# Two-block transformer kernel: pacing of the top-k steps against the expert row gathers, and a new order for the late output-projection halves and conv taps in the second block

A Trainium2 kernel in Tile, reviewed for correctness before it was run.

## The reference

~~~python
import jax, jax.numpy as jnp
from jax import lax
import numpy as np
import math
D_MODEL = 2048
BATCH = 1
SEQ = 256
DEPTH = 1
D_CONV = D_MODEL // 2
CONV_WIDTH = 3
N_HEADS = 16
N_KV_HEADS = 4
HEAD_DIM = 64
D_ATTN = N_HEADS * HEAD_DIM
D_KV = N_KV_HEADS * HEAD_DIM
WINDOW = 128
BLOCK = 128
ROPE_THETA = 10000.0
N_BRANCH = 2
D_FF = 5632
EPS = 1e-6
SPLIT_SIZES = (D_CONV, D_CONV, D_CONV, D_ATTN, D_KV, D_KV, D_MODEL, D_MODEL)
SPLIT_POINTS = tuple(int(p) for p in np.cumsum(SPLIT_SIZES)[:-1])
D_IN_PROJ = int(sum(SPLIT_SIZES))
def rmsnorm(x, g):
    xf = x.astype(jnp.float32)
    y = xf * lax.rsqrt(jnp.mean(xf * xf, axis=-1, keepdims=True) + EPS)
    return (y * g.astype(jnp.float32)).astype(x.dtype)
def centred_dwconv3(x, w):
    xp = jnp.pad(x, ((0, 0), (1, 1), (0, 0)))
    return xp[:, :-2] * w[0] + xp[:, 1:-1] * w[1] + xp[:, 2:] * w[2]
def rope(x, seq_len):
    half = HEAD_DIM // 2
    inv_freq = ROPE_THETA ** (-jnp.arange(0, half, dtype=jnp.float32) / half)
    ang = jnp.arange(seq_len, dtype=jnp.float32)[:, None] * inv_freq[None, :]
    cos = jnp.cos(ang)[None, :, None, :]
    sin = jnp.sin(ang)[None, :, None, :]
    xf = x.astype(jnp.float32)
    x1, x2 = xf[..., :half], xf[..., half:]
    out = jnp.concatenate([x1 * cos - x2 * sin, x2 * cos + x1 * sin], axis=-1)
    return out.astype(x.dtype)
def banded_window_attention(q, k, v, sink):
    b, s = q.shape[0], q.shape[1]
    nb = s // BLOCK
    grp = N_HEADS // N_KV_HEADS
    qb = q.reshape(b, nb, BLOCK, N_KV_HEADS, grp, HEAD_DIM)
    pad = ((0, 0), (BLOCK, BLOCK), (0, 0), (0, 0))
    kp = jnp.pad(k, pad).reshape(b, nb + 2, BLOCK, N_KV_HEADS, HEAD_DIM)
    vp = jnp.pad(v, pad).reshape(b, nb + 2, BLOCK, N_KV_HEADS, HEAD_DIM)
    kb = jnp.concatenate([kp[:, :-2], kp[:, 1:-1], kp[:, 2:]], axis=2)
    vb = jnp.concatenate([vp[:, :-2], vp[:, 1:-1], vp[:, 2:]], axis=2)
    scale = HEAD_DIM ** -0.5
    scores = jnp.einsum('bnqkgd,bnskd->bnkgqs', qb, kb).astype(jnp.float32) * scale
    blk = jnp.arange(nb)[:, None, None]
    qpos = blk * BLOCK + jnp.arange(BLOCK)[None, :, None]
    kpos = (blk - 1) * BLOCK + jnp.arange(3 * BLOCK)[None, None, :]
    mask = (jnp.abs(kpos - qpos) <= WINDOW) & (kpos >= 0) & (kpos < s)
    scores = jnp.where(mask[None, :, None, None], scores, -jnp.inf)
    sk = sink.astype(jnp.float32).reshape(1, 1, N_KV_HEADS, grp, 1)
    m = jnp.maximum(jnp.max(scores, axis=-1), sk)
    p = jnp.exp(scores - m[..., None])
    denom = jnp.sum(p, axis=-1) + jnp.exp(sk - m)
    p = (p / denom[..., None]).astype(v.dtype)
    out = jnp.einsum('bnkgqs,bnskd->bnqkgd', p, vb)
    return out.reshape(b, s, N_HEADS, HEAD_DIM)
def first_inputs(seed: int = 0) -> dict:
    key = jax.random.key(seed)
    ks = jax.random.split(key, 16)
    f32 = jnp.float32
    def nrm(k, shape, fan_in):
        return jax.random.normal(k, shape, f32) * (fan_in ** -0.5)
    x = jax.random.normal(ks[0], (BATCH, SEQ, D_MODEL), f32)
    return {
        "x": x,
        "norm_mix_g": 1.0 + 0.02 * jax.random.normal(ks[1], (DEPTH, D_MODEL), f32),
        "w_in": nrm(ks[2], (DEPTH, D_MODEL, D_IN_PROJ), D_MODEL),
        "b_gate": 0.02 * jax.random.normal(ks[3], (DEPTH, N_BRANCH * D_MODEL), f32),
        "conv_a_w": nrm(ks[4], (DEPTH, CONV_WIDTH, D_CONV), CONV_WIDTH),
        "w_out_a": nrm(ks[5], (DEPTH, D_CONV, D_MODEL), D_CONV),
        "sink_logits": 0.5 * jax.random.normal(ks[6], (DEPTH, N_HEADS), f32),
        "w_o_attn": nrm(ks[7], (DEPTH, D_ATTN, D_MODEL), D_ATTN),
        "w_mix_out": nrm(ks[8], (DEPTH, D_MODEL, D_MODEL), D_MODEL),
        "norm_ffn_g": 1.0 + 0.02 * jax.random.normal(ks[9], (DEPTH, D_MODEL), f32),
        "ffn_w_up": nrm(ks[10], (DEPTH, D_MODEL, 2 * D_FF), D_MODEL),
        "ffn_conv_w": nrm(ks[11], (DEPTH, CONV_WIDTH, 2 * D_FF), CONV_WIDTH),
        "ffn_conv_b": 0.02 * jax.random.normal(ks[12], (DEPTH, 2 * D_FF), f32),
        "ffn_w_down": nrm(ks[13], (DEPTH, D_FF, D_MODEL), D_FF),
        "norm_final_g": 1.0 + 0.02 * jax.random.normal(ks[14], (D_MODEL,), f32),
    }
def first_block(x, norm_mix_g, w_in, b_gate, conv_a_w, w_out_a, sink_logits, w_o_attn,
              w_mix_out, norm_ffn_g, ffn_w_up, ffn_conv_w, ffn_conv_b, ffn_w_down,
              norm_final_g):
    b, s, _ = x.shape
    h = x
    for l in range(DEPTH):
        u = rmsnorm(h, norm_mix_g[l])
        z = u @ w_in[l]
        b_a, c_a, v_a, q, k, v, gl_a, gl_b = jnp.split(z, SPLIT_POINTS, axis=-1)
        y_a = (b_a * centred_dwconv3(c_a * v_a, conv_a_w[l])) @ w_out_a[l]
        q = rope(q.reshape(b, s, N_HEADS, HEAD_DIM), s)
        k = rope(k.reshape(b, s, N_KV_HEADS, HEAD_DIM), s)
        v = v.reshape(b, s, N_KV_HEADS, HEAD_DIM)
        att = banded_window_attention(q, k, v, sink_logits[l])
        y_b = att.reshape(b, s, D_ATTN) @ w_o_attn[l]
        g_a = jax.nn.sigmoid(gl_a + b_gate[l, :D_MODEL])
        g_b = jax.nn.sigmoid(gl_b + b_gate[l, D_MODEL:])
        h = h + (g_a * y_a + g_b * y_b) @ w_mix_out[l]
        u2 = rmsnorm(h, norm_ffn_g[l])
        up = centred_dwconv3(u2 @ ffn_w_up[l], ffn_conv_w[l]) + ffn_conv_b[l]
        a, gv = up[..., :D_FF], up[..., D_FF:]
        h = h + (jax.nn.silu(a) * gv) @ ffn_w_down[l]
    return rmsnorm(h, norm_final_g)
D_MIX = D_MODEL
CONV_CH = D_MIX // 2
N_Q_HEADS = (D_MIX - CONV_CH) // HEAD_DIM
N_KV_HEADS_2 = 2
GQA_GROUP = N_Q_HEADS // N_KV_HEADS_2
ATTN_CH = N_Q_HEADS * HEAD_DIM
KV_CH = N_KV_HEADS_2 * HEAD_DIM
IN_COLS = 2 * CONV_CH + ATTN_CH + 2 * KV_CH
CONV_K = 31
ROT_DIM = HEAD_DIM // 4
ROPE_THETA_2 = 500000.0
N_KEYS = 128
N_EXPERTS = N_KEYS * N_KEYS
PEER_HEADS = 8
PEER_KEY_DIM = 256
PEER_HALF = PEER_KEY_DIM // 2
PEER_TOPK = 16
PEER_CHUNK = 128
def rms_norm(x, g):
    xf = x.astype(jnp.float32)
    y = xf * lax.rsqrt(jnp.mean(xf * xf, axis=-1, keepdims=True) + EPS)
    return (y * g.astype(jnp.float32)).astype(x.dtype)
def layer_norm(x, g, b):
    xf = x.astype(jnp.float32)
    mu = jnp.mean(xf, axis=-1, keepdims=True)
    var = jnp.mean(jnp.square(xf - mu), axis=-1, keepdims=True)
    y = (xf - mu) * lax.rsqrt(var + EPS)
    return (y * g.astype(jnp.float32) + b.astype(jnp.float32)).astype(x.dtype)
def partial_rotary(t, cos, sin):
    half = ROT_DIM // 2
    r1 = t[..., :half]
    r2 = t[..., half:ROT_DIM]
    return jnp.concatenate([r1 * cos - r2 * sin, r2 * cos + r1 * sin, t[..., ROT_DIM:]], axis=-1)
def conv_group(u, conv_dw_w, conv_dw_b, conv_ln_g, conv_ln_b):
    a, gate = jnp.split(u, 2, axis=-1)
    h = a * jax.nn.sigmoid(gate)
    h = lax.conv_general_dilated(
        h, conv_dw_w[:, None, :].astype(h.dtype), window_strides=(1,),
        padding=[(CONV_K - 1, 0)], dimension_numbers=("NWC", "WIO", "NWC"),
        feature_group_count=CONV_CH) + conv_dw_b
    h = layer_norm(h, conv_ln_g, conv_ln_b)
    return jax.nn.silu(h)
def swa_group(q, k, v, positions, q_norm_g, k_norm_g, attn_sinks):
    B, S, _ = q.shape
    nb = S // BLOCK
    q = rms_norm(q.reshape(B, S, N_Q_HEADS, HEAD_DIM), q_norm_g)
    k = rms_norm(k.reshape(B, S, N_KV_HEADS_2, HEAD_DIM), k_norm_g)
    v = v.reshape(B, S, N_KV_HEADS_2, HEAD_DIM)
    inv_freq = ROPE_THETA_2 ** (-jnp.arange(0, ROT_DIM, 2, dtype=jnp.float32) / ROT_DIM)
    ang = positions.astype(jnp.float32)[..., None] * inv_freq
    cos = jnp.cos(ang)[:, :, None, :].astype(q.dtype)
    sin = jnp.sin(ang)[:, :, None, :].astype(q.dtype)
    q = partial_rotary(q, cos, sin)
    k = partial_rotary(k, cos, sin)
    qb = q.reshape(B, nb, BLOCK, N_KV_HEADS_2, GQA_GROUP, HEAD_DIM)
    pad = ((0, 0), (BLOCK, 0), (0, 0), (0, 0))
    kb = jnp.pad(k, pad).reshape(B, nb + 1, BLOCK, N_KV_HEADS_2, HEAD_DIM)
    vb = jnp.pad(v, pad).reshape(B, nb + 1, BLOCK, N_KV_HEADS_2, HEAD_DIM)
    k_band = jnp.concatenate([kb[:, :-1], kb[:, 1:]], axis=2)
    v_band = jnp.concatenate([vb[:, :-1], vb[:, 1:]], axis=2)
    scores = jnp.einsum("bnqhgd,bnshd->bnhgqs", qb, k_band).astype(jnp.float32)
    scores = scores * (1.0 / math.sqrt(HEAD_DIM))
    blk = jnp.arange(nb)[:, None, None]
    qpos = blk * BLOCK + jnp.arange(BLOCK)[None, :, None]
    kpos = (blk - 1) * BLOCK + jnp.arange(2 * BLOCK)[None, None, :]
    mask = (kpos <= qpos) & (qpos - kpos < WINDOW) & (kpos >= 0)
    scores = jnp.where(mask[None, :, None, None], scores, -1e30)
    sink = attn_sinks.astype(jnp.float32).reshape(1, 1, N_KV_HEADS_2, GQA_GROUP, 1, 1)
    m = jnp.maximum(jnp.max(scores, axis=-1, keepdims=True), sink)
    p = jnp.exp(scores - m)
    denom = jnp.sum(p, axis=-1, keepdims=True) + jnp.exp(sink - m)
    probs = (p / denom).astype(v.dtype)
    out = jnp.einsum("bnhgqs,bnshd->bnqhgd", probs, v_band)
    return out.reshape(B, S, ATTN_CH)
def peer(xn, peer_w_q, peer_sub_keys, peer_u, peer_v):
    B, S, D = xn.shape
    T = B * S
    xt = xn.reshape(T, D)
    qh = (xt @ peer_w_q).reshape(T, PEER_HEADS, 2, PEER_HALF)
    sub = jnp.einsum("thpc,hpnc->thpn", qh, peer_sub_keys).astype(jnp.float32)
    v1, i1 = lax.top_k(sub[:, :, 0], PEER_TOPK)
    v2, i2 = lax.top_k(sub[:, :, 1], PEER_TOPK)
    cand = (v1[..., :, None] + v2[..., None, :]).reshape(T, PEER_HEADS, PEER_TOPK * PEER_TOPK)
    vals, cidx = lax.top_k(cand, PEER_TOPK)
    e1 = jnp.take_along_axis(i1, cidx // PEER_TOPK, axis=-1)
    e2 = jnp.take_along_axis(i2, cidx % PEER_TOPK, axis=-1)
    experts = e1 * N_KEYS + e2
    gates = jax.nn.softmax(vals, axis=-1).astype(xn.dtype)
    nc = T // PEER_CHUNK
    def chunk_fn(args):
        xc, ec, gc = args
        u_sel = jnp.take(peer_u, ec, axis=0)
        h = jnp.einsum("cd,chkd->chk", xc, u_sel)
        a = jax.nn.gelu(h, approximate=False) * gc
        v_sel = jnp.take(peer_v, ec, axis=0)
        return jnp.einsum("chk,chkd->cd", a, v_sel)
    y = lax.map(chunk_fn, (xt.reshape(nc, PEER_CHUNK, D),
                           experts.reshape(nc, PEER_CHUNK, PEER_HEADS, PEER_TOPK),
                           gates.reshape(nc, PEER_CHUNK, PEER_HEADS, PEER_TOPK)))
    return y.reshape(B, S, D)
def second_inputs(seed: int = 0) -> dict:
    key = jax.random.key(seed)
    ks = jax.random.split(key, 20)
    f32 = jnp.float32
    nrm = lambda k, shape, s: jax.random.normal(k, shape, f32) * s
    positions = jnp.broadcast_to(jnp.arange(SEQ, dtype=jnp.int32)[None, :], (BATCH, SEQ))
    return {
        "x": nrm(ks[0], (BATCH, SEQ, D_MODEL), 1.0),
        "positions": positions,
        "norm1_g": 1.0 + nrm(ks[1], (D_MODEL,), 0.02),
        "w_in": nrm(ks[2], (D_MODEL, IN_COLS), D_MODEL ** -0.5),
        "b_in": nrm(ks[3], (IN_COLS,), 0.02),
        "conv_dw_w": nrm(ks[4], (CONV_K, CONV_CH), CONV_K ** -0.5),
        "conv_dw_b": nrm(ks[5], (CONV_CH,), 0.02),
        "conv_ln_g": 1.0 + nrm(ks[6], (CONV_CH,), 0.02),
        "conv_ln_b": nrm(ks[7], (CONV_CH,), 0.02),
        "q_norm_g": 1.0 + nrm(ks[8], (HEAD_DIM,), 0.02),
        "k_norm_g": 1.0 + nrm(ks[9], (HEAD_DIM,), 0.02),
        "attn_sinks": nrm(ks[10], (N_Q_HEADS,), 0.5),
        "w_out": nrm(ks[11], (D_MIX, D_MODEL), D_MIX ** -0.5),
        "norm2_g": 1.0 + nrm(ks[12], (D_MODEL,), 0.02),
        "peer_w_q": nrm(ks[13], (D_MODEL, PEER_HEADS * PEER_KEY_DIM), D_MODEL ** -0.5),
        "peer_sub_keys": nrm(ks[14], (PEER_HEADS, 2, N_KEYS, PEER_HALF), PEER_HALF ** -0.5),
        "peer_u": nrm(ks[15], (N_EXPERTS, D_MODEL), D_MODEL ** -0.5),
        "peer_v": nrm(ks[16], (N_EXPERTS, D_MODEL), PEER_HEADS ** -0.5),
    }
def second_block(x, positions, norm1_g, w_in, b_in, conv_dw_w, conv_dw_b, conv_ln_g, conv_ln_b,
              q_norm_g, k_norm_g, attn_sinks, w_out, norm2_g, peer_w_q, peer_sub_keys,
              peer_u, peer_v):
    for _ in range(DEPTH):
        xn = rms_norm(x, norm1_g)
        proj = xn @ w_in + b_in
        c0 = 2 * CONV_CH
        conv_in = proj[..., :c0]
        q = proj[..., c0:c0 + ATTN_CH]
        k = proj[..., c0 + ATTN_CH:c0 + ATTN_CH + KV_CH]
        v = proj[..., c0 + ATTN_CH + KV_CH:]
        conv_out = conv_group(conv_in, conv_dw_w, conv_dw_b, conv_ln_g, conv_ln_b)
        attn_out = swa_group(q, k, v, positions, q_norm_g, k_norm_g, attn_sinks)
        mixed = jnp.concatenate([conv_out, attn_out], axis=-1)
        x = x + mixed @ w_out
        x = x + peer(rms_norm(x, norm2_g), peer_w_q, peer_sub_keys, peer_u, peer_v)
    return x
def setup_inputs(seed=0):
    out = dict(first_inputs(seed))
    for name, value in second_inputs(seed + 1).items():
        if name != "x":
            out[name + "_2"] = value
    return out
def reference(
    x, norm_mix_g, w_in, b_gate, conv_a_w, w_out_a, sink_logits, w_o_attn, w_mix_out,
    norm_ffn_g, ffn_w_up, ffn_conv_w, ffn_conv_b, ffn_w_down, norm_final_g, positions_2,
    norm1_g_2, w_in_2, b_in_2, conv_dw_w_2, conv_dw_b_2, conv_ln_g_2, conv_ln_b_2, q_norm_g_2,
    k_norm_g_2, attn_sinks_2, w_out_2, norm2_g_2, peer_w_q_2, peer_sub_keys_2, peer_u_2,
    peer_v_2,
):
    x = first_block(
        x, norm_mix_g, w_in, b_gate, conv_a_w, w_out_a, sink_logits, w_o_attn, w_mix_out,
        norm_ffn_g, ffn_w_up, ffn_conv_w, ffn_conv_b, ffn_w_down, norm_final_g,
    )
    return second_block(
        x, positions_2, norm1_g_2, w_in_2, b_in_2, conv_dw_w_2, conv_dw_b_2, conv_ln_g_2,
        conv_ln_b_2, q_norm_g_2, k_norm_g_2, attn_sinks_2, w_out_2, norm2_g_2, peer_w_q_2,
        peer_sub_keys_2, peer_u_2, peer_v_2,
    )
_drawn_inputs = setup_inputs
def setup_inputs(seed=0):
    import zlib
    import numpy as np
    out = dict(_drawn_inputs(seed))
    spreads = {}
    factors = {'b_gate': 4.656,
     'sink_logits': 8.0,
     'norm1_g_2': 2.89,
     'conv_ln_g_2': 13.504,
     'conv_ln_b_2': 13.058,
     'q_norm_g_2': 7.602,
     'k_norm_g_2': 8.0,
     'attn_sinks_2': 164.902,
     'conv_dw_b_2': 6.001,
     'norm2_g_2': 5.788}
    for name, (base, spread) in spreads.items():
        noise = np.random.default_rng([zlib.crc32(name.encode()), seed]).standard_normal(out[name].shape)
        drawn = base * np.exp(spread * noise) if base else spread * noise
        out[name] = __import__('jax').numpy.asarray(drawn.astype(out[name].dtype))
    for name, factor in factors.items():
        out[name] = (out[name] * factor).astype(out[name].dtype)
    return out
~~~

## The kernel before

This version read memory that it had not written, or went out of bounds:

~~~text
RuntimeError: Attempt to read data for sbuf tensor ex_19400 (id: 2158) accessed memory that's uninitialized
~~~

Parts that the change does not touch are left out, as marked.

~~~python
from contextlib import ExitStack
import numpy as np
import concourse.bass as bass
import concourse.tile as tile
from concourse import mybir
from concourse._compat import with_exitstack
F32 = mybir.dt.float32
F32R = mybir.dt.float32r
BF16 = mybir.dt.bfloat16
I32 = mybir.dt.int32
U32 = mybir.dt.uint32
AF = mybir.ActivationFunctionType
OP = mybir.AluOpType
AX = mybir.AxisListType
PSUM = bass.MemoryType.PSUM
P = 128
T = 256
D = 2048
DC = D // P
EPS = 1e-6
DFF = 5632
NEXP = 16384
LAG = 3
NPE = 2
Q32 = ()
ER = 5
NSUB = 1
STEPS = ((0, 0),)
SEV = 5
UPC = ((0, 4), (4, 4), (8, 3))
TK = (2, 4, 6)
EG = (0, 0, 0, 2, 4, 6, 8, 8)
TKU = (2, 12, 22, 32, 42)
UL = 126
UB = (5, 4)
VPACE, UPACE, UR = False, True, 4
N32 = (6, 7)
VR, VB, VLAG = 6, 3, 2
TAPS = (15, 16, 8)
CF = 2
PRE, PREK = 4, 3
XPAD = 1792
VPAD = 2576
DVL = 16
LASTQ = 2
WL, SL = 4, 5
XLAG = 1
LE, LS = False, True
LATE = 1
GROUPS = [8, 8, 8, 8, 8, 4]
KC, FW = 4, 256
UC = 11
DU = UC * P
DV = 1472
TWO_PI = 2.0 * np.pi
C1 = 6.28125
C2 = float(np.float32(1.9340515136718750e-3))
C3 = TWO_PI - C1 - C2
def chunked(v):
    return np.ascontiguousarray(np.asarray(v).reshape(-1, P).T)
def tiles_of(w):
    k, n = w.shape
    a = w.reshape(k // (KC * P), KC, P, n // FW, FW)
    return np.ascontiguousarray(a.transpose(3, 0, 2, 1, 4)).reshape(-1, P, KC * FW)
def arrange(inp):
    a = {}
# ... lines 67 to 124 left out
    a["qkg_2"] = np.ascontiguousarray(np.stack([np.tile(qg, 2), np.tile(kg, 2)], axis=1))
# ... lines 126 to 132 left out
    wo = np.concatenate([wo[:1024], wo[1024:].reshape(16, 64, D)[order].reshape(1024, D)])
    a["w_out2"] = tiles_of(wo)
    vec("g1_2", inp["norm1_g_2"])
    vec("g2_2", inp["norm2_g_2"])
# ... lines 137 to 149 left out
def constants():
# ... lines 151 to 176 left out
    c["iota"] = np.tile(np.arange(P, dtype=f)[None], (P, 1))
    c["iotac"] = np.arange(P, dtype=f)[:, None]
    c["ident"] = np.eye(P, dtype=f)
    return c
@with_exitstack
def body(ctx: ExitStack, tc: tile.TileContext, a, out):
    nc = tc.nc
    V, S, G, PE = nc.vector, nc.scalar, nc.gpsimd, nc.tensor
    cp = ctx.enter_context(tc.tile_pool(name="cp", bufs=1))
    pp = ExitStack()
    pmm = pp.enter_context(tc.tile_pool(name="pmm", bufs=4, space=PSUM))
    psc = pp.enter_context(tc.tile_pool(name="psc", bufs=1, space=PSUM))
    ptp = pp.enter_context(tc.tile_pool(name="ptp", bufs=2, space=PSUM))
    dp = ctx.enter_context(tc.tile_pool(name="dp", bufs=1, space=bass.MemoryType.DRAM))
    pc = ExitStack()
    cc = pc.enter_context(tc.tile_pool(name="cc", bufs=1))
    pa = ExitStack()
    act = pa.enter_context(tc.tile_pool(name="act", bufs=1))
    p1 = ExitStack()
    def right(stack, name, bufs=1):
        return stack.enter_context(tc.tile_pool(name=name, bufs=bufs, side="right", reuse_waits="tile"))
# ... lines 198 to 201 left out
    p0 = ExitStack()
    tm = right(p0, "tm", 2)
    hT = rc.tile([P, DC, T], F32, name="hT")
    def const(name, dtype=F32, pool=rc):
        shape = list(a[name].shape)
        t = pool.tile(shape, dtype, name="c_" + name)
        nc.sync.dma_start(t, a[name])
        return t
    g_mix = const("g_mix")
    first = []
    for i in range(4):
        nc.sync.dma_start(hT[:, 4 * i:4 * i + 4], a["xT"][:, 4 * i:4 * i + 4])
        if i < PRE:
            raw0 = wp.tile([P, KC * FW], F32, tag="raw", name="wr", bufs=4)
            nc.sync.dma_start(raw0, a["w_kqv"][i])
            first.append(raw0)
    def row(name, n):
        t = rc.tile([P, n], F32, name="c_" + name)
        nc.sync.dma_start(t, a[name].to_broadcast([P, n]))
        return t
    onesD = rc.tile([P, P], F32, name="onesD")
    V.memset(onesD, 1.0 / D)
    def after(inst, other, wait=True):
        kind = mybir.DependencyClass.Sync if wait else mybir.DependencyClass.NoSync
        tc.add_manual_dep(inst.ins, other.ins.name,
# ... lines 227 to 230 left out
    eps = cp.tile([P, 1], F32, name="eps")
    warm = cp.tile([P, 1], F32, name="warm")
    V.memset(eps, EPS)
    def rstd_of(v, pool, preload=True, out=None, lean=False):
        n = v.shape[-1]
        s = pool.tile([P, 512], F32, name="rs_s", bufs=1)[:, :n]
# ... lines 237 to 239 left out
        if preload:
            after(ln, pre, False)
        r = pool.tile([P, 512], F32, name="rs_r", bufs=1)[:, :n]
        S.activation(r, s, AF.Exp, scale=-0.5)
        if lean:
            S.activation(s, r, AF.Square)
        else:
            V.tensor_tensor(s, r, r, OP.mult)
        V.scalar_tensor_tensor(s, s, -0.5, v, OP.mult, OP.mult)
        out = r if out is None else out
        V.scalar_tensor_tensor(out, s, 1.5, r, OP.add, OP.mult)
        return out
    def plus_eps(ps, pool, n=T, scale=1.0, lean=False):
        v = pool.tile([P, 512], F32, name="rs_v", bufs=1)[:, :n]
        if lean:
            S.activation(v, ps, AF.Identity, bias=eps, scale=scale)
        else:
            V.tensor_scalar(v, ps, scale, EPS, OP.mult, OP.add)
        return v
    class MeanSquare:
        def __init__(self, tag="sq0"):
            self.tot = tm.tile([P, 4, T], F32, tag=tag, name="sq_" + tag, bufs=2 if tag == "at_p" else 1)
        def feed(self, src, i, n=4, g=None):
            o = i * n % 4
            tot = self.tot[:, o:o + n]
            sq = tot if i * n < 4 else tm.tile([P, 4, T], F32, tag="at_p", name="sq")[:, :n]
            if g is None:
                S.activation(sq, src[:, n * i:n * i + n], AF.Square)
            else:
                for k in range(n):
                    c = n * i + k
                    S.activation(sq[:, k], src[:, c], AF.Square, scale=g[:, c:c + 1])
            if i * n >= 4:
                V.tensor_tensor(tot, tot, sq, OP.add)
        def end(self):
            ps = ptp.tile([P, 512], F32, tag="tp", name="ps_norm")
            for i in range(4):
                PE.matmul(ps[:, :T], onesD, self.tot[:, i], start=i == 0, stop=i == 3)
            return ps[:, :T]
    def mean_square(src, n=4):
        m = MeanSquare()
        for i in range(n):
            m.feed(src, i)
        return m.end()
    def slot(name, dtype=F32, n=8192):
        return bp.tile([P, n], dtype, tag="slot", name=name)
    def cut(t, o, *shape):
        n = int(np.prod(shape))
        v = t[:, o:o + n]
        return v.rearrange("p (a b) -> p a b", a=shape[0]) if len(shape) == 2 else v
    def tmp(name, tag, dtype=F32):
        return tm.tile([P, T], dtype, tag=tag, name=name)
    def prep(u, c, g):
        S.activation(u[:, c, 0:T], hT[:, c], AF.Copy, scale=g[:, c:c + 1])
        V.scalar_tensor_tensor(u[:, c, T:2 * T], hT[:, c], g[:, c:c + 1], u[:, c, 0:T].bitcast(F32),
                               OP.mult, OP.subtract)
    class Chunks:
        def __init__(self, name):
            self.a = act.tile([P, UC, 2 * T], F32R, tag="act_a", name=name + "_a")
            self.b = act.tile([P, DC - UC, 2 * T], F32R, tag="act_b", name=name + "_b")
        def __getitem__(self, i):
            c = i[1]
            t, c = (self.a, c) if c < UC else (self.b, c - UC)
            return t[:, c, i[2]]
    def actin(name):
        return Chunks(name)
    def kept(name, tag):
        return rk.tile([P, T], F32, tag=tag, name=name)
    def by_token(t, name):
        pt = ptp.tile([P, 512], F32, tag="tp", name="ps_bt")
        for tt in range(2):
            PE.transpose(pt[:, tt * P:(tt + 1) * P], t[:, tt * P:(tt + 1) * P], ident)
        k = rk.tile([P, 2], F32, name=name)
        V.tensor_copy(k, pt[:, :T].rearrange("p (a b) -> p a b", a=2)[:, :, 0])
        return k
    def twice(t):
        return t[:, None, :].to_broadcast([P, 2, T])
    def scaled(ps, rr, name):
        t = tm.tile([P, 512], F32, tag="td", name=name, bufs=3)
        V.tensor_tensor(t.rearrange("p (a b) -> p a b", a=2), ps.rearrange("p (a b) -> p a b", a=2),
                        twice(rr), OP.mult)
        return t
    low = []
    def wsplit(src, pool, n, nm, bufs, sb, size=None):
        if first:
            raw = first.pop(0)
        else:
            raw = pool.tile([P, size or n], F32, tag="raw", name=nm + "r", bufs=bufs)[:, :n]
            nc.sync.dma_start(raw, src)
        hi = pool.tile([P, size or n], F32R, tag="hi", name=nm + "h", bufs=sb)[:, :n]
        lo = pool.tile([P, size or n], F32R, tag="lo", name=nm + "l", bufs=sb)[:, :n]
        S.activation(hi, raw, AF.Copy)
        low.append(V.tensor_tensor(lo, raw, hi.bitcast(F32), OP.subtract))
        return hi, lo
    def wtile(name, i):
        return wsplit(a[name][i], wp, KC * FW, "w", 4, 3)
    def three(o, wh, wl, xh, xl, start, stop):
        PE.matmul(o, wh, xh, start=start, stop=False, skip_group_check=True)
        PE.matmul(o, wh, xl, start=False, stop=False, skip_group_check=True)
        return PE.matmul(o, wl, xh, start=False, stop=stop, skip_group_check=True)
    def gemm(w, x, c0, ps, n_f, first, last):
        hi, lo = w
        for j in range(n_f):
            for k in range(KC):
                s = slice(k * FW + j * P, k * FW + (j + 1) * P)
                three(ps[:, j * T:(j + 1) * T], hi[:, s], lo[:, s], x[:, c0 + k, 0:T], x[:, c0 + k, T:2 * T],
                      first and j == 0 and k == 0, last and j == n_f - 1 and k == KC - 1)
    def proj(name, i, x, kt=4, c0=0):
        ps = pmm.tile([P, 512], F32, tag="mm", name="ps_" + name)
        for k in range(kt):
            gemm(wtile(name, i * kt + k), x, c0 + KC * k, ps, 2, k == 0, k == kt - 1)
        return ps
    def proj32(name, i, x, g):
        ps = pmm.tile([P, 512], F32, tag="mm", name="ps_" + name)
        for kt in range(DC // KC):
            w = wp.tile([P, KC * FW], F32, tag="raw", name="w32", bufs=4)
            nc.sync.dma_start(w, a[name][i * (DC // KC) + kt])
            for k in range(KC):
                c = KC * kt + k
                S.activation(w[:, k * FW:(k + 1) * FW], w[:, k * FW:(k + 1) * FW], AF.Copy, scale=g[:, c:c + 1])
            for j in range(2):
                for k in range(KC):
                    c = KC * kt + k
                    PE.matmul(ps[:, j * T:(j + 1) * T], w[:, k * FW + j * P:k * FW + (j + 1) * P], x[:, c],
                              start=c == 0 and j == 0, stop=c == DC - 1 and j == 1, skip_group_check=True)
        return ps
    def gemm_tok(w, x, c0, ps, col, f0, n, first, last):
        hi, lo = w
        for tt in range(2):
            o = ps[:, col + tt * n:col + (tt + 1) * n]
            for k in range(KC):
                s = slice(k * FW + f0, k * FW + f0 + n)
                xh = x[:, c0 + k, tt * P:(tt + 1) * P]
                xl = x[:, c0 + k, T + tt * P:T + (tt + 1) * P]
                st = first and tt == 0 and k == 0
                en = last and tt == 1 and k == KC - 1
                PE.matmul(o, xh, hi[:, s], start=st, stop=False, skip_group_check=True)
                PE.matmul(o, xl, hi[:, s], start=False, stop=False, skip_group_check=True)
                PE.matmul(o, xh, lo[:, s], start=False, stop=en, skip_group_check=True)
    def rope(src, dst, rotm, cos, sin):
        pr = ptp.tile([P, 512], F32, tag="tp", name="ps_rot")
        PE.matmul(pr[:, :T], rotm, src, start=True, stop=True)
        t = tmp("rp_t", "tb")
        V.tensor_tensor(t, src, cos, OP.mult)
        V.tensor_tensor(dst, pr[:, :T], sin, OP.mult)
        V.tensor_tensor(dst, dst, t, OP.add)
    def attention(qT, kT, vtok, heads, qb, sinkrow, maskof, half, kch, qch, vcol, dst, dch):
        kts = [kt for kt in range(2) if maskof[kt] is not None]
        n = len(kts)
        ps = psc.tile([P, 4, 256], F32, tag="sc", name="ps_sc")
        lohi = slice(half * 64, half * 64 + 64)
        for j in range(4):
            q = qT[lohi, qch + j, qb * P:(qb + 1) * P]
            masked = [kt for kt in kts if maskof[kt] >= 0]
            PE.matmul(ps[:, j, :n * P], q, kT[lohi, kch, kts[0] * P:(kts[-1] + 1) * P],
                      start=True, stop=not masked, skip_group_check=True)
            for kt in masked:
                i = kts.index(kt)
                PE.matmul(ps[:, j, i * P:(i + 1) * P], identb, masks[:, 1 + maskof[kt], :],
                          start=False, stop=kt == masked[-1], skip_group_check=True)
        sk = sinkrow[:, heads[0]:heads[0] + 4]
        m = tm.tile([P, 4], F32, name="at_m")
        V.tensor_reduce(m, ps[:, :, :n * P], AX.X, OP.max)
        V.tensor_tensor(m, m, sk, OP.max)
        nm = tm.tile([P, 4], F32, name="at_nm")
        V.tensor_scalar(nm, m, -1.0, None, OP.mult)
        es = tm.tile([P, 4], F32, name="at_es")
        V.tensor_tensor(es, sk, m, OP.subtract)
        S.activation(es, es, AF.Exp)
        den = tm.tile([P, 4], F32, name="at_den")
        p = tm.tile([P, 4, 256], F32, tag="at_p", name="at_p")
# ... lines 411 to 415 left out
        for j in range(4):
            S.activation(p[:, j, :n * P], p[:, j, :n * P], AF.Copy, scale=den[:, j:j + 1])
        yield
        pts = []
        for i in range(n):
            pt = ptp.tile([P, 512], F32, tag="tp", name="ps_pt")
            for j in range(4):
                PE.transpose(pt[:, j * P:(j + 1) * P], p[:, j, i * P:(i + 1) * P], ident)
            st = tm.tile([P, 512], F32, tag="td", name="at_pt", bufs=3)
            S.activation(st, pt, AF.Copy)
            pts.append(st)
        po = ptp.tile([P, 512], F32, tag="tp", name="ps_o")
        for i, kt in enumerate(kts):
            for h in range(2):
                PE.matmul(po[h * 64:(h + 1) * 64, :256], vtok[:, kt, vcol:vcol + 64],
                          pts[i][:, h * 256:(h + 1) * 256], start=i == 0, stop=i == n - 1,
                          skip_group_check=True)
        src = po[:, :256].rearrange("p (j q) -> p j q", j=2)
        hi = dst[:, dch:dch + 2, qb * P:(qb + 1) * P]
# ... lines 435 to 438 left out
    pk = pmm.tile([P, 512], F32, tag="mm", name="ps_k")
    for k in range(4):
        for c in range(4 * k, 4 * k + 4) if k < PREK else range(4 * k, DC) if k == PREK else ():
            prep(u, c, g_mix)
        gemm(wtile("w_kqv", k), u, 4 * k, pk, 2, k == 0, k == 3)
    mats = const("mats")
    rotm1, rotm2, ones64 = (mats[:, i, :] for i in range(3))
# ... lines 446 to 449 left out
    r1sq = rk.tile([P, T], F32, tag="rb", name="r1sq")
# ... lines 451 to 473 left out
    ps = pmm.tile([P, 512], F32, tag="mm", name="ps_v")
# ... lines 475 to 481 left out
    def attend1(g, qb):
        return attention(qT, kT, vtok, range(4 * g, 4 * g + 4), qb, sink1, ((-1, 0), (1, -1))[qb],
                  g % 2, g // 2, 4 * (g // 2), 64 * g, ab, 8 + 2 * g)
    def end(unit):
        if unit is not None:
            next(unit, None)
# ... lines 488 to 538 left out
    rope2 = tm.tile([P, 2, T], F32, name="rope2", bufs=1)
# ... lines 540 to 544 left out
    MAGIC = 12582912.0
# ... lines 546 to 563 left out
    def down(gi, f, n, then=None):
        for i in range(8):
            ps = pmm.tile([P, 512], F32, tag="mm", name="ps_dn")
# ... lines 567 to 583 left out
    for gi, n in enumerate(GROUPS):
        f = cut(slot("ff", F32R), 0, 8, 2 * T)
        for i in range(n):
            ps = scaled(proj("w_up", up0 + i, u), r2, "up")
            cs = []
            for j in range(2):
                ch = 44 * j + up0 + i
                s = ps[:, j * T:(j + 1) * T]
                t = tmp("ff_t%d" % j, "t" + "ab"[j])
                S.activation(t, s, AF.Identity, bias=cb_f[:, ch:ch + 1], scale=cw_f[:, ch, 1:2])
                V.scalar_tensor_tensor(t[:, 1:], s[:, :T - 1], cw_f[:, ch, 0:1], t[:, 1:], OP.mult, OP.add)
                V.scalar_tensor_tensor(t[:, :T - 1], s[:, 1:], cw_f[:, ch, 2:3], t[:, :T - 1], OP.mult, OP.add)
                cs.append(t)
            sa = tmp("ff_s", "tc")
            S.activation(sa, cs[0], AF.Silu)
            V.tensor_tensor(sa, sa, cs[1], OP.mult)
            split(f, i, sa)
            if i == 0 and gi:
                down(gi - 1, *before)
        before = f, n
        up0 += n
    down(len(GROUPS) - 1, f, GROUPS[-1], finish)
    b_in2 = const("b_in2")
    cw_2 = const("cw_2")
# ... lines 608 to 614 left out
    hp = cut(cq, 0, 8, T + 30)
    co = cut(cq, 2288, 8, T)
    qT = cut(cq, 4336, 8, T)
    kT = cut(cq, 6384, 1, T)
    vtok = cut(cq, 6640, 2, 256)
    hb_in2 = rc.tile([P, 16], F32, name="hb_in2")
# ... lines 621 to 623 left out
    s1 = rk.tile([P, T], F32, tag="rb", name="s1")
    V.tensor_scalar(s1, m3[0].end(), EPS, None, OP.add)
    v = tm.tile([P, 512], F32, name="rs_v", bufs=1)[:, :T]
    V.scalar_tensor_tensor(v, s1, EPS, m3[1].end(), OP.mult, OP.add)
    r3 = rstd_of(v, tm, out=kept("r3", "ra"))
    rf = rstd_of(s1, tm, out=s1)
    mixed = cut(slot("mixed", F32R), 0, DC, 2 * T)
    def qk_norm(src, ch, n, isk, dsts):
        for j in range(n):
            S.activation(src[:, j * T:(j + 1) * T], src[:, j * T:(j + 1) * T], AF.Identity,
                         bias=b_in2[:, ch + j:ch + j + 1])
        sq = tm.tile([P, 4, T], F32, tag="at_p", name="qk_q").rearrange("p a b -> p (a b)")[:, :n * T]
        S.activation(sq, src, AF.Square)
        pn = ptp.tile([P, 512], F32, tag="tp", name="ps_qn")[:, :n * T]
        PE.matmul(pn, ones64, sq, start=True, stop=True)
        r = rstd_of(plus_eps(pn, tm, n * T, lean=LE), tm, isk, lean=LS)
        V.scalar_tensor_tensor(src, src, qkg_2[:, isk:isk + 1], r, OP.mult, OP.mult)
        for j in range(n):
# ... lines 642 to 644 left out
    def tap(n):
        for _ in range(min(n, len(taps))):
            i, k = taps.pop(0)
            if k == 0:
                V.tensor_scalar(co[:, i], hp[:, i, 0:T], cw_2[:, i, 0:1], cb_2[:, i:i + 1], OP.mult, OP.add)
            else:
                V.scalar_tensor_tensor(co[:, i], hp[:, i, k:k + T], cw_2[:, i, k:k + 1], co[:, i],
                                       OP.mult, OP.add)
    def conv_in(i):
        ps = scaled(proj32("w_in2", i, hT, g_both) if i in N32 else proj("w_in2", i, u), r3, "ag")
        S.activation(ps[:, T:2 * T], ps[:, T:2 * T], AF.Tanh, bias=hb_in2[:, 2 * i + 1:2 * i + 2], scale=0.5)
        S.activation(ps[:, 0:T], ps[:, 0:T], AF.Identity, bias=hb_in2[:, 2 * i:2 * i + 1], scale=0.5)
        V.scalar_tensor_tensor(hp[:, i, 30:], ps[:, T:2 * T], 1.0, ps[:, 0:T], OP.add, OP.mult)
        taps.extend((i, k) for k in range(31))
    for i in range(CF):
        conv_in(i)
        tap(TAPS[2])
    src = scaled(proj("w_in2", 8, u), r3, "kv_s")
    vT = tmp("v_s", "ta")
    S.activation(vT, src[:, T:], AF.Identity, bias=b_in2[:, 17:18])
    qk_norm(src[:, :T], 16, 1, 1, [kT[:, 0]])
    pt = ptp.tile([P, 512], F32, tag="tp", name="ps_vt")
    for tt in range(2):
        PE.transpose(pt[:, tt * P:(tt + 1) * P], vT[:, tt * P:(tt + 1) * P], ident)
    S.activation(vtok[:, :, :P], pt[:, :T].rearrange("p (a b) -> p a b", a=2), AF.Copy)
    tap(TAPS[2])
    for i in range(4):
        src = scaled(proj("w_in2", 9 + i, u), r3, "q_s")
        qk_norm(src, 18 + 2 * i, 2, 0, [qT[:, 2 * i], qT[:, 2 * i + 1]])
        tap(TAPS[2])
    unit = None
    units = [(sg, g, qb) for sg in range(2) for g in range(2) for qb in range(2)]
    for i in range(8):
        if i + CF < 8:
            conv_in(i + CF)
        sg, g, qb = units[i]
        end(unit)
        unit = attention(qT, kT, vtok, range(8 * g + 4 * sg, 8 * g + 4 * sg + 4), qb, sink2,
                  ((0, None), (2, 0))[qb], g, 0, 4 * sg, 64 * g, mixed, 8 + 4 * sg + 2 * g)
        next(unit)
        tap(TAPS[0])
    def out_half(i, h):
        ps = pmm.tile([P, 512], F32, tag="mm", name="ps_out2")
        for k in range(2):
            gemm(wtile("w_out2", i * 4 + 2 * h + k), mixed, 8 * h + KC * k, ps, 2, k == 0, k == 1)
        add_residual(ps, i)
    for i in range(8):
        for c in (2 * i, 2 * i + 1):
            V.scalar_tensor_tensor(hT[:, c], hT[:, c], g_fin[:, c:c + 1], rf, OP.mult, OP.mult)
        if i == 0:
            end(unit)
        if i < 8 - LATE:
            out_half(i, 1)
        tap(TAPS[1])
    tap(len(taps))
    pm = ptp.tile([P, 512], F32, tag="tp", name="ps_mu")
    for c in range(8):
        PE.matmul(pm[:, :T], onesD, co[:, c], start=c == 0, stop=c == 7)
    for i in range(8 - LATE, 8):
        out_half(i, 1)
    for c in range(8):
        V.scalar_tensor_tensor(co[:, c], pm[:, :T], -2.0, co[:, c], OP.mult, OP.add)
    r = rstd_of(plus_eps(mean_square(co, 2), tm, scale=2.0, lean=LE), tm, lean=LS)
    for c in range(8):
        V.tensor_tensor(co[:, c], co[:, c], r, OP.mult)
        t = tmp("ln_t", "ta")
        S.activation(t, co[:, c], AF.Silu, bias=lnb_2[:, c:c + 1], scale=lng_2[:, c:c + 1])
        split(mixed, c, t)
    u = actin("u4")
    m4 = MeanSquare()
    x2 = cut(slot("x2"), 0, 2, D)
    x2d = dp.tile([2, P, D], F32, name="x2d")
    def to_tokens(i):
        pt = ptp.tile([P, 512], F32, tag="tp", name="ps_tt")
        for j in range(2):
            for tt in range(2):
                PE.transpose(pt[:, (2 * tt + j) * P:(2 * tt + j + 1) * P], hT[:, 2 * i + j, tt * P:(tt + 1) * P], ident)
        S.activation(x2[:, :, 2 * i * P:(2 * i + 2) * P], pt.rearrange("p (a b) -> p a b", a=2), AF.Copy)
    for i in range(8):
        out_half(i, 0)
        prep(u, 2 * i, g2_2)
        prep(u, 2 * i + 1, g2_2)
        if i % 2:
            m4.feed(hT, i // 2)
        if i >= XLAG:
            to_tokens(i - XLAG)
    ex = cp.tile([P, 2, P], I32, name="ex")
    ef = cc.tile([P, 2, 2, P], F32, name="ef")
    gate = cc.tile([P, 2, P], F32, name="gate")
    hg = cc.tile([P, 2, P], F32, name="hg")
    xg = cc.tile([P, 2, D - DU], F32, name="xg")
    r4 = cc.tile([P, T], F32, name="r4")
    iota = const("iota", pool=cp)
    iotac = const("iotac", pool=cp)
    rstd_of(plus_eps(m4.end(), tm), tm, out=r4)
    r4t = by_token(r4, "r4t")
    g2row = tm.tile([P, 4, T], F32, tag="at_p", name="g2row").rearrange("p a b -> p (a b)")[:, :D - DU]
# ... lines 742 to 750 left out
    tk = pt_.enter_context(tc.tile_pool(name="tk", bufs=2, reuse_waits="tile"))
    keysT = cut(kq, 0, 16, P)
    nc.sync.dma_start(keysT, a["keysT"])
    def topk(h, sub, spread=False):
        def turn(inst):
            if spread:
                after(inst, low[-1], False)
        v16 = tk.tile([P, 4, 16], F32, name="tk_v", bufs=1)
        i16 = tk.tile([P, 4, 16], U32, name="tk_i", bufs=1)
# ... lines 760 to 768 left out
        i16f = tk.tile([P, 4, 16], F32, name="tk_if", bufs=1)
        turn(V.tensor_copy(i16f, i16))
        sl = slice(16 * h, 16 * h + 16)
        cands = tk.tile([P, 2, 16, 16], F32, name="tk_c", bufs=1)
# ... lines 773 to 775 left out
        vals = tk.tile([P, 2, 16], F32, name="tk_vals", bufs=1)
        ci = tk.tile([P, 2, 16], U32, name="tk_ci", bufs=1)
# ... lines 778 to 787 left out
        nm = tk.tile([P, 2], F32, name="tk_nm")
        turn(V.tensor_scalar(nm, vals[:, :, 0], -1.0, None, OP.mult))
        gs = tk.tile([P, 2], F32, name="tk_gs")
# ... lines 791 to 793 left out
        cx = tk.tile([P, 2, 2, 16], U32, name="tk_cx", bufs=1)
        V.tensor_scalar(cx[:, :, 0], ci, 4, None, OP.logical_shift_right)
        V.tensor_scalar(cx[:, :, 1], ci, 15, None, OP.bitwise_and)
        cxf = tk.tile([P, 4, 16], F32, name="tk_cf", bufs=1)
# ... lines 798 to 802 left out
                            iota[:, None, None, 0:16].to_broadcast([P, 2, 16, 16]), OP.is_equal))
            G.tensor_tensor(oh, oh, i16f[:, 2 * tt:2 * tt + 2, None, :].to_broadcast([P, 2, 16, 16]), OP.mult)
            yield
        for tt in range(2):
            turn(V.tensor_reduce(ef[:, tt, :, sl], ohs[tt], AX.X, OP.add))
            yield
        turn(V.scalar_tensor_tensor(ex[:, :, sl], ef[:, :, 0, sl], 128.0, ef[:, :, 1, sl], OP.mult, OP.add))
        V.reciprocal(gs, gs)
        V.tensor_tensor(gate[:, :, sl], gate[:, :, sl], gs[:, :, None].to_broadcast([P, 2, 16]), OP.mult)
        yield
    class Rows:
        def __init__(self, t, n, cols):
            self.t, self.n, self.cols, self.i = t, n, cols, 0
        def get(self, name, tt, s, pace):
            k = self.i % self.n
            self.i += 1
            v = self.t[:, k * self.cols:(k + 1) * self.cols]
            g = G.indirect_dma_start(out=v, out_offset=None, in_=a[name],
                                     in_offset=bass.IndirectOffsetOnAxis(ap=ex[:, tt, s:s + 1], axis=0))
            if pace is not None:
                after(g, pace)
            return v
    urows = [Rows(cut(kq, 3072, ER * (D - DU)), ER, D - DU)]
    todo = [(tt, s) for s in range(P) for tt in range(2)]
    pend = []
    def u_dot(keep):
        while len(pend) > keep:
            v, tt, s = pend.pop(0)
            g = V.tensor_tensor_reduce(out=v, in0=v, in1=xg[:, tt], scale=1.0, scalar=0.0,
                                       op0=OP.mult, op1=OP.add, accum_out=hg[:, tt, s:s + 1])
            after(g, low[-1], False)
    def u_gather(n, pace=None):
        for _ in range(min(n, len(todo))):
            tt, s = todo.pop(0)
            u_dot(urows[0].n - 1)
            pend.append((urows[0].get("u_rows", tt, s, pace), tt, s))
        u_dot(LAG)
    subs = []
    subd = dp.tile([8, P, 512], F32, name="subd")
    for h in range(8):
        ps = proj32("w_pq", h, hT, g2_2) if h in Q32 else proj("w_pq", h, u)
        qs = cut(kq, 2048 + 512 * (h % 2), 512)
        S.activation(qs, ps, AF.Copy)
        pk = ptp.tile([P, 512], F32, tag="tp", name="ps_sub")
        for tt in range(2):
            for p in range(2):
                PE.matmul(pk[:, (2 * tt + p) * P:(2 * tt + p + 1) * P],
                          qs[:, p * T + tt * P:p * T + (tt + 1) * P], keysT[:, 2 * h + p, :],
                          start=True, stop=True, skip_group_check=True)
        early = h < len(TK)
        sub = cut(kq, 6272 + 512 * h, 512) if early else tk.tile([P, 512], F32, name="sub", bufs=NSUB)
        for tt in range(2):
            S.activation(sub[:, tt * T:(tt + 1) * T], pk[:, tt * T:(tt + 1) * T], AF.Copy,
                         scale=r4t[:, tt:tt + 1])
        if not early:
            nc.sync.dma_start(subd[h], sub)
        subs.append(sub)
        if h in TK:
            for _ in topk(TK.index(h), subs[TK.index(h)]):
                pass
        if EG[h]:
            u_gather(EG[h], None)
    u_dot(0)
    p1.close()
    ph = ExitStack()
    ha = right(ph, "ha").tile([P, T, P], F32, name="ha")
    pu = ExitStack()
    us = pu.enter_context(tc.tile_pool(name="us", bufs=2, reuse_waits="tile"))
    urows[0] = Rows(act.tile([P, 2 * T * (DC - UC)], F32, tag="act_b", name="urows"), UR, D - DU)
    running = []
    e1d = dp.tile([T, P], F32, name="e1d")
    def by_slot(src, pt):
        for tt in range(2):
            PE.transpose(pt[:, tt * P:(tt + 1) * P], src[:, tt], ident)
        S.activation(src, pt[:, :T].rearrange("p (a b) -> p a b", a=2), AF.Copy)
    def step():
        while running:
            if next(running[0], True) is None:
                return True
            running.pop(0)
    xa = u.a
    pace = None
    for i in range(64):
        ps = pmm.tile([P, 512], F32, tag="mm", name="ps_u")
        for b in range(2):
            e2 = 2 * i + b
            for p, (c0, n) in enumerate(UPC):
                if (b, p) in STEPS or (i % SEV == 0 and (b, p) == (1, 1)):
                    step()
                hi, lo = wsplit(a["u_dense"][e2][:, c0 * P:(c0 + n) * P], us, n * P, "u", *UB, UPC[0][1] * P)
                for k in range(n):
                    c = c0 + k
                    s = slice(k * P, (k + 1) * P)
                    mm = three(ps[:, b * T:(b + 1) * T], hi[:, s], lo[:, s], xa[:, c, 0:T],
                               xa[:, c, T:2 * T], b == 0 and c == 0, b == 1 and c == UC - 1)
            u_gather(len(todo) - max(0, 2 * P - sum(EG)) * max(0, UL - e2 - 1) // UL, pace)
            pace = mm if UPACE else None
        S.activation(ha[:, :, 2 * i:2 * i + 2].rearrange("p t b -> p b t"),
                     ps.rearrange("p (b t) -> p b t", b=2), AF.Copy)
        if i == 60:
            for tt in range(2):
                nc.sync.dma_start(e1d[tt * P:(tt + 1) * P], ef[:, tt, 0])
            for src in (ef[:, :, 0], ef[:, :, 1], gate):
                by_slot(src, ptp.tile([P, 512], F32, tag="tp", name="ps_sl"))
        if i in TKU:
            h = len(TK) + TKU.index(i)
            while step():
                pass
            sub = tk.tile([P, 512], F32, name="sub", bufs=NSUB)
            nc.sync.dma_start(sub, subd[h])
            running.append(topk(h, sub, True))
    u_dot(0)
    S.activation(warm, eps, AF.Gelu)
# ... lines 916 to 919 left out
    av = cp.tile([P, 2, P], F32, name="av")
    px = ExitStack()
    xp = px.enter_context(tc.tile_pool(name="xp", bufs=2, reuse_waits="tile"))
    pp.close()
    pq = px.enter_context(tc.tile_pool(name="pq", bufs=1, space=PSUM, reuse_waits="tile"))
    by_slot(hg, pq.tile([P, 512], F32, tag="tr", name="ps_sl", bufs=2))
    NB = 8
    NO = 4
    def ring(name, n):
        return [xp.tile([P, NB * P], F32, name="%s%d" % (name, k), bufs=1) for k in range(n)]
    oh2s = ring("oh2", NO)
    o1s = [xp.tile([P, 4, P], F32, name="o1_%d" % k, bufs=1) for k in range(4)]
    aT = xp.tile([P, T], F32, name="aT", bufs=1)
    if XPAD:
        xp.tile([P, XPAD], F32, name="xpad", bufs=1)
# ... lines 935 to 937 left out
    class Block:
        def __init__(self, b):
# ... lines 940 to 944 left out
            nc.sync.dma_start(self.p1, e1d[ts].rearrange("t s -> (t s)")[None].to_broadcast([P, NB * P]))
            first_p1.append(V.tensor_scalar(self.p1, self.p1, iotac, None, OP.is_equal))
            self.oh2 = oh2s[b % NO].rearrange("p (a b) -> p a b", a=NB)
            oh = V.tensor_tensor(self.oh2, ef[:, self.tt, 1, self.of, None].to_broadcast([P, NB, P]),
                                 iota[:, None, :].to_broadcast([P, NB, P]), OP.is_equal)
            after(oh, first_p1[0], False)
            self.o1 = {}
            self.hs = xp.tile([P, NB], F32, name="hs")
        def choose(self, q):
            ps = pq.tile([P, 512], F32, name="ps_sel", bufs=3)
            for j in range(4):
                i = 4 * q + j
                PE.matmul(ps[:, j * P:(j + 1) * P], self.p1[:, i * P:(i + 1) * P], ha[:, self.b * NB + i, :],
                          start=True, stop=True, skip_group_check=True)
            for j in range(4):
                i = 4 * q + j
                scr = xp.tile([P, P], F32, name="scr")
                V.tensor_tensor_reduce(out=scr, in0=ps[:, j * P:(j + 1) * P], in1=self.oh2[:, i], scale=1.0,
                                       scalar=0.0, op0=OP.mult, op1=OP.add, accum_out=self.hs[:, i:i + 1])
        def gate(self, lo, hi):
# ... lines 965 to 971 left out
        def weigh(self, q):
            o1 = o1s[(self.b * (NB // 4) + q) % 4]
            pt = pq.tile([P, 512], F32, tag="tr", name="ps_p1", bufs=2)
            for j in range(4):
                t = self.b * NB + 4 * q + j
                if j < NPE:
                    i = 4 * q + j
                    PE.transpose(pt[:, j * P:(j + 1) * P], self.p1[:, i * P:(i + 1) * P], ident)
                    S.activation(o1[:, j], pt[:, j * P:(j + 1) * P], AF.Copy, scale=aT[:, t:t + 1])
                else:
# ... lines 982 to 985 left out
        def spread(self, q):
            ps = pq.tile([P, 512], F32, name="ps_a", bufs=3)
# ... lines 988 to 992 left out
    NQ, QB = T // 4, NB // 4
# ... lines 994 to 1007 left out
    for tt in range(2):
        pt = pq.tile([P, 512], F32, tag="tr", name="ps_av", bufs=2)
# ... lines 1010 to 1013 left out
    vs = ctx.enter_context(tc.tile_pool(name="vs", bufs=2, reuse_waits="tile"))
    py = ctx.enter_context(tc.tile_pool(name="py", bufs=1, space=PSUM, reuse_waits="tile"))
    yg = vs.tile([P, 2, D - DV], F32, name="yg", bufs=1)
    for tt in range(2):
        G.dma_start(yg[:, tt], x2d[tt][:, DV:])
    vrows = Rows(vs.tile([P, VR * (D - DV)], F32, name="vrows", bufs=1), VR, D - DV)
    ahs, als = (vs.tile([P, 2, 2, T], F32R, name=n, bufs=1) for n in ("ah", "al"))
    his, los = [], []
    for k in (1, 0):
        his.insert(0, vs.tile([P, DV], F32R, name="vhi%d" % k, bufs=1))
        los.insert(0, vs.tile([P, DV], F32R, name="vlo%d" % k, bufs=1))
    if VPAD:
        vs.tile([P, VPAD], F32, name="vpad", bufs=1)
    raws = [vs.tile([P, DV], F32, name="vraw%d" % k, bufs=1) for k in range(VB)]
# ... lines 1028 to 1041 left out
    y = [[py.tile([P, 512], F32, name="y%d%d" % (tt, c)) for c in range(3)] for tt in range(2)]
# ... lines 1043 to 1076 left out
def kernel(**inputs):
# ... lines 1078 to 1081 left out
    args = {n: nc.dram_tensor("in_" + n, v.shape, mybir.dt.from_np(v.dtype), kind="ExternalInput").ap()
            for n, v in arrays.items()}
    out = nc.dram_tensor("out_0", (2, P, D), F32, kind="ExternalOutput").ap()
# ... lines 1085 to 1089 left out
~~~

## The change

The change makes each gather of expert rows wait, at emission, until the top-k of the head that owns its slot has been written out in full. `chosen` counts the finished heads, and `u_gather` calls `step()` until the head it needs is there; `STEPS` now advances the running top-k twice per pair of `e2` values. In the second block, conv taps are redistributed. Two output-projection halves are held back, so that the tensor engine has work behind the layer-norm mean and mean-square matmuls while the vector and scalar engines finish the statistics.

~~~diff
--- before.py
+++ after.py
@@ -24,9 +24,9 @@
 NPE = 2
 Q32 = ()
 ER = 5
 NSUB = 1
-STEPS = ((0, 0),)
+STEPS = ((0, 0), (1, 0))
 SEV = 5
 UPC = ((0, 4), (4, 4), (8, 3))
 TK = (2, 4, 6)
 EG = (0, 0, 0, 2, 4, 6, 8, 8)
@@ -35,9 +35,9 @@
 UB = (5, 4)
 VPACE, UPACE, UR = False, True, 4
 N32 = (6, 7)
 VR, VB, VLAG = 6, 3, 2
-TAPS = (15, 16, 8)
+TAPS = (20, 20, 6)
 CF = 2
 PRE, PREK = 4, 3
 XPAD = 1792
 VPAD = 2576
@@ -45,9 +45,10 @@
 LASTQ = 2
 WL, SL = 4, 5
 XLAG = 1
 LE, LS = False, True
-LATE = 1
+LATE = 2
+LATE2 = 1
 GROUPS = [8, 8, 8, 8, 8, 4]
 KC, FW = 4, 256
 UC = 11
 DU = UC * P
@@ -273,9 +274,9 @@
                 V.tensor_tensor(tot, tot, sq, OP.add)
         def end(self):
             ps = ptp.tile([P, 512], F32, tag="tp", name="ps_norm")
             for i in range(4):
-                PE.matmul(ps[:, :T], onesD, self.tot[:, i], start=i == 0, stop=i == 3)
+                self.last = PE.matmul(ps[:, :T], onesD, self.tot[:, i], start=i == 0, stop=i == 3)
             return ps[:, :T]
     def mean_square(src, n=4):
         m = MeanSquare()
         for i in range(n):
@@ -332,19 +333,21 @@
         low.append(V.tensor_tensor(lo, raw, hi.bitcast(F32), OP.subtract))
         return hi, lo
     def wtile(name, i):
         return wsplit(a[name][i], wp, KC * FW, "w", 4, 3)
-    def three(o, wh, wl, xh, xl, start, stop):
-        PE.matmul(o, wh, xh, start=start, stop=False, skip_group_check=True)
+    def three(o, wh, wl, xh, xl, start, stop, behind=None):
+        m = PE.matmul(o, wh, xh, start=start, stop=False, skip_group_check=True)
+        if behind:
+            after(m, behind, False)
         PE.matmul(o, wh, xl, start=False, stop=False, skip_group_check=True)
         return PE.matmul(o, wl, xh, start=False, stop=stop, skip_group_check=True)
-    def gemm(w, x, c0, ps, n_f, first, last):
+    def gemm(w, x, c0, ps, n_f, first, last, behind=None):
         hi, lo = w
         for j in range(n_f):
             for k in range(KC):
                 s = slice(k * FW + j * P, k * FW + (j + 1) * P)
                 three(ps[:, j * T:(j + 1) * T], hi[:, s], lo[:, s], x[:, c0 + k, 0:T], x[:, c0 + k, T:2 * T],
-                      first and j == 0 and k == 0, last and j == n_f - 1 and k == KC - 1)
+                      first and j == 0 and k == 0, last and j == n_f - 1 and k == KC - 1, behind)
     def proj(name, i, x, kt=4, c0=0):
         ps = pmm.tile([P, 512], F32, tag="mm", name="ps_" + name)
         for k in range(kt):
             gemm(wtile(name, i * kt + k), x, c0 + KC * k, ps, 2, k == 0, k == kt - 1)
@@ -682,12 +685,12 @@
         unit = attention(qT, kT, vtok, range(8 * g + 4 * sg, 8 * g + 4 * sg + 4), qb, sink2,
                   ((0, None), (2, 0))[qb], g, 0, 4 * sg, 64 * g, mixed, 8 + 4 * sg + 2 * g)
         next(unit)
         tap(TAPS[0])
-    def out_half(i, h):
+    def out_half(i, h, behind=None):
         ps = pmm.tile([P, 512], F32, tag="mm", name="ps_out2")
         for k in range(2):
-            gemm(wtile("w_out2", i * 4 + 2 * h + k), mixed, 8 * h + KC * k, ps, 2, k == 0, k == 1)
+            gemm(wtile("w_out2", i * 4 + 2 * h + k), mixed, 8 * h + KC * k, ps, 2, k == 0, k == 1, behind)
         add_residual(ps, i)
     for i in range(8):
         for c in (2 * i, 2 * i + 1):
             V.scalar_tensor_tensor(hT[:, c], hT[:, c], g_fin[:, c:c + 1], rf, OP.mult, OP.mult)
@@ -698,14 +701,20 @@
         tap(TAPS[1])
     tap(len(taps))
     pm = ptp.tile([P, 512], F32, tag="tp", name="ps_mu")
     for c in range(8):
-        PE.matmul(pm[:, :T], onesD, co[:, c], start=c == 0, stop=c == 7)
-    for i in range(8 - LATE, 8):
-        out_half(i, 1)
+        mean = PE.matmul(pm[:, :T], onesD, co[:, c], start=c == 0, stop=c == 7)
+    for i in range(8 - LATE, 8 - LATE2):
+        out_half(i, 1, mean)
     for c in range(8):
         V.scalar_tensor_tensor(co[:, c], pm[:, :T], -2.0, co[:, c], OP.mult, OP.add)
-    r = rstd_of(plus_eps(mean_square(co, 2), tm, scale=2.0, lean=LE), tm, lean=LS)
+    mc = MeanSquare()
+    for i in range(2):
+        mc.feed(co, i)
+    mc = mc.end(), mc.last
+    for i in range(8 - LATE2, 8):
+        out_half(i, 1, mc[1])
+    r = rstd_of(plus_eps(mc[0], tm, scale=2.0, lean=LE), tm, lean=LS)
     for c in range(8):
         V.tensor_tensor(co[:, c], co[:, c], r, OP.mult)
         t = tmp("ln_t", "ta")
         S.activation(t, co[:, c], AF.Silu, bias=lnb_2[:, c:c + 1], scale=lng_2[:, c:c + 1])
@@ -808,8 +817,9 @@
             yield
         turn(V.scalar_tensor_tensor(ex[:, :, sl], ef[:, :, 0, sl], 128.0, ef[:, :, 1, sl], OP.mult, OP.add))
         V.reciprocal(gs, gs)
         V.tensor_tensor(gate[:, :, sl], gate[:, :, sl], gs[:, :, None].to_broadcast([P, 2, 16]), OP.mult)
+        chosen.append(h)
         yield
     class Rows:
         def __init__(self, t, n, cols):
             self.t, self.n, self.cols, self.i = t, n, cols, 0
@@ -830,11 +840,20 @@
             v, tt, s = pend.pop(0)
             g = V.tensor_tensor_reduce(out=v, in0=v, in1=xg[:, tt], scale=1.0, scalar=0.0,
                                        op0=OP.mult, op1=OP.add, accum_out=hg[:, tt, s:s + 1])
             after(g, low[-1], False)
+    running = []
+    chosen = []
+    def step():
+        while running:
+            if next(running[0], True) is None:
+                return True
+            running.pop(0)
     def u_gather(n, pace=None):
         for _ in range(min(n, len(todo))):
             tt, s = todo.pop(0)
+            while len(chosen) <= s // 16:
+                step()
             u_dot(urows[0].n - 1)
             pend.append((urows[0].get("u_rows", tt, s, pace), tt, s))
         u_dot(LAG)
     subs = []
@@ -868,19 +887,13 @@
     ha = right(ph, "ha").tile([P, T, P], F32, name="ha")
     pu = ExitStack()
     us = pu.enter_context(tc.tile_pool(name="us", bufs=2, reuse_waits="tile"))
     urows[0] = Rows(act.tile([P, 2 * T * (DC - UC)], F32, tag="act_b", name="urows"), UR, D - DU)
-    running = []
     e1d = dp.tile([T, P], F32, name="e1d")
     def by_slot(src, pt):
         for tt in range(2):
             PE.transpose(pt[:, tt * P:(tt + 1) * P], src[:, tt], ident)
         S.activation(src, pt[:, :T].rearrange("p (a b) -> p a b", a=2), AF.Copy)
-    def step():
-        while running:
-            if next(running[0], True) is None:
-                return True
-            running.pop(0)
     xa = u.a
     pace = None
     for i in range(64):
         ps = pmm.tile([P, 512], F32, tag="mm", name="ps_u")
~~~

## The check

The check is the build for the chip, then a run in the instruction-level simulator with its race detector on. The run must end, and the outputs must be finite and agree with the reference within bounds. The ways it can end:

A. it passes
B. a data race: two accesses to the same memory (SBUF, PSUM or DRAM) that nothing orders, a PSUM bank conflict among them
C. a semaphore race: a wait that different increments can meet, or an increment or clear that is not ordered with a wait and can change what the wait sees
D. deadlock or hang: instructions wait on each other for ever, whether the build finds the cycle, the simulator stops, or the run times out
E. NaN or inf turns up in an output or on the way
F. wrong values: finite, but they differ from the reference by more than the check allows
G. a read of memory that was never written or still holds another tile's data, or an access out of bounds
H. the build refuses the kernel: no space, an operand or instruction that the hardware rules do not allow, or a check of the builder such as low-precision accumulation
I. the chip stops the program with an error

## The review, before the run

**Slots of `ex` (the earlier failure).** `ex[:, :, sl]` is written near the end of `topk`, and the gather reads `ex[:, tt, s:s+1]`. Tile orders the read after the write only if the write is emitted first.

After the head loop `sum(EG)` = 28 gathers are done, all with s < 14. They need head 0 only, which finishes at h = 2, before `EG[3]`. In the main loop `228 * (125 - e2) // 126` gathers remain after each e2. The first slot of each later head is popped as follows:

| Head | e2 | i | Top-k emitted by |
|---|---|---|---|
| 1, 2 | from 2 on | from 1 on | before the loop (`TK`) |
| 3 | 37 | 18 | flush at i = 12 |
| 4 | 55 | 27 | flush at i = 22 |
| 5 | 72 | 36 | flush at i = 32 |
| 6 | 90 | 45 | flush at i = 42 |
| 7 | 108 | 54 | no later flush |

Only head 7 was exposed. It starts at the end of i = 42, and the old `STEPS` gave it 11 + 2 + 1 = 14 steps before its first gather. The new one gives 22 + 2 + 1 = 25. If that is still short, `while len(chosen) <= s // 16: step()` drains the generator.

**Endless loop at build.** The guard would spin if `running` were empty and the head missing. By the table every needed head is already finished or, for head 7, in `running`. `chosen.append(h)` comes after the writes of `ex` and `gate` and before the last `yield`, so draining always raises the count. Early heads pass through the same line. `running`, `chosen` and `step` are defined before the head loop, and the later `running = []` is gone.

**In-place transposes at i = 60.** `by_slot` overwrites `ef` and `gate`. Head 7 is forced complete by i = 54, so no top-k write follows. Later gathers read only `ex`.

**Late output halves.** The first loop covers i = 0..5, the second i = 6, the third i = 7, so every half is emitted once. `hT` is scaled by `g_fin` and `rf` for all chunks before the late `add_residual` calls. These halves read `mixed` chunks 8..15, while the conv result is split into chunks 0..7.

**`behind` edges.** `after(m, behind, False)` orders PE behind an earlier PE matmul. `mean` and `mc[1]` need only `onesD`, `co`, `pm`, `ps_norm` and the square tiles, none of which waits for a weight tile of the held halves. All edges point backward in emission, so the three `hi`/`lo` slots and four `raw` slots cannot close a cycle. `mc.end(), mc.last` is evaluated left to right, so `last` exists.

**PSUM.** `ptp` has two slots. `pm` has its last reader emitted before `ps_norm` is written, and `ps_norm` is now held across one half that takes its accumulator from `pmm`. Each bank keeps one start flag on its first matmul. The PSUM page of the Trainium skill says a start clears the bits of the whole bank in the written quadrants; the unstarted second column half therefore overwrites correctly. The new edges cannot move the start, because writes to one bank stay ordered.

**Taps.** There are 8 × 31 = 248. The new counts take 42 of the 62 available, then 160 over the units, then the last 46. `tap(len(taps))` still precedes the mean. The queue is FIFO, so k = 0 initialises each `co[:, i]`.

**Numerics.** The layer-norm scale is unchanged: 1/2048 over 1024 channels, corrected by 2. `MeanSquare` is fed the same two groups of four.

**Space.** No tile or pool is added beyond what `mean_square` already allocated. The head-loop cuts of `kq` end at 7808 of 8192.

**Least trust.** The code after the gathers was probably never reached in the earlier run: Gelu gating, one-hot selection, the value phase with its padded pools. Several of its lines are not shown. The change does not touch it, but a fault there would have been hidden by the `ex` read.

Chances: A 0.82, B 0.03, C 0.01, D 0.04, E 0.01, F 0.03, G 0.04, H 0.02, I 0.00.

Forecast: A

## The result

The version passed the check.

## Why

**The gathers and `ex`.** The version before stopped on a read of `ex` bytes that nothing had written. Tile builds a dependency from accesses already emitted, so a gather emitted before `turn(V.scalar_tensor_tensor(ex[:, :, sl], ...` has no write to wait for.

The counts point to head 7. Its first slot, s = 112, is popped when at most 31 pairs remain. `228 * (125 - e2) // 126` first falls that low at e2 = 108, which is i = 54, b = 0. Head 7 joins `running` at the end of i = 42, and no later entry of `TKU` drains it. The old `STEPS` gave it 11 + 2 + 1 = 14 steps before that gather. Heads 3 to 6 are drained at i = 12, 22, 32 and 42, before their first gathers.

Two things now help. `STEPS` gives 22 + 2 + 1 = 25 steps by the same point. In addition `while len(chosen) <= s // 16:` calls `step()` until the head that owns the slot has passed `chosen.append(h)`, a line that stands after the write of `ex`. The second holds whatever the number of yields.

Small slips here, all not run:
- `<` in place of `<=` would let the first gather of a head pass with that head unfinished.
- An append placed before the write of `ex`, with a `yield` between the two, could bring the same read back.
- An append after the last `yield` would still work, because `step()` goes on to exhaust the generator.
- A needed head that was neither in `chosen` nor in `running` would make the `while` spin for ever at build. Heads 0 to 2 are finished in the head loop through the same append line, heads 3 to 6 by the drains above, and head 7 is in `running`, so this does not arise.

**The held output halves.** With `LATE = 2` and `LATE2 = 1` the three loops emit i = 0..5, then 6, then 7, so each `out_half(i, 1)` occurs once. They read `mixed` chunks 8 to 15, while the layer norm writes chunks 0 to 7 through `split(mixed, c, t)`.

`after(m, behind, False)` points to an earlier matmul on the same engine. The matmuls of `mean` and `mc[1]` read `onesD` and `co` or values derived from it, never the weights of a held half. Code order is therefore an order that meets every edge. One held half takes two weight tiles, and `wtile` gives `hi` and `lo` three slots each.

Only the first matmul of `three` carries the edge. The other two write the same PSUM columns and stay behind it through Tile's own tracking.

**PSUM.** `pm` and `ps_norm` share the two slots of `ptp`. The reader of `pm` is emitted before `mc.end()`, and the held half accumulates in `pmm`. Each accumulator still has a single start flag, on its first matmul.

**Taps.** 42 + 160 + 46 = 248 = 8 × 31. `tap(len(taps))` stands before the matmuls that read `co`, so no channel is averaged half-finished.

**Not settled.** No run shows either half of the `ex` change alone. The number of yields before the write of `ex` is partly in lines left out, so whether 25 steps would have been enough without the guard is open. The error names `ex` but not a head; head 7 rests on the count. The speed gained is not shown.

## On a chip

The simulator pass does not show that the chip's ScalarE functions agree as closely. The Trainium skill's page "ScalarE: Activation LUTs" reports measured errors of up to 165 ULP for exp on [1,2), and the code uses exp in `attention` (in `rstd_of` a correction step follows it) and later picks experts by a discrete top-k, where a near tie could fall the other way. Nothing shown measures that on a chip.

## The review in hindsight

The forecast was right. The deciding step was the table of first gathers per head: it left head 7 as "Only head 7 was exposed" and then closed it by the guard, without needing the number of yields that the left-out lines hide. The check that the guard cannot spin, because every needed head is finished or in `running`, was the necessary second half.

One argument was right but brief. "All edges point backward in emission, so the three `hi`/`lo` slots and four `raw` slots cannot close a cycle" holds because tiles of one tag take their slots in code order, which the review left unsaid. A count was available and not given: the half held behind `mean` needs two weight tiles against three slots. The review also did not say that only the first matmul of `three` carries the new edge.

The place named as least trusted, the code after the gathers, held. The suspicion was reasonable, since the earlier stop could have hidden a fault there.

## What to carry to other kernels

Where a generator's writes are interleaved with another loop's reads, count for each consumer the latest point at which its producer is drained, and look hardest at the last producer, which may have no later drain. A pacing constant gives a margin; a guard at the read that advances the producer until it has finished gives the order of emission itself, from which Tile builds the wait. Check that the guard's count rises only after the write, and that it can always rise.
